# A change to a kernel

A Trainium2 kernel in raw Bass. Each change is traced through the code before it is run; then its result is given, and at the end why.

## The inputs

From the reference program:

~~~python
D_MODEL = 2048
BATCH = 1
SEQ = 1024
DEPTH = 1
DEC_BATCH = 8
DEC_SEQ = 16
PAST_LEN = 2048
CHUNK = 64
D_MIX = D_MODEL
D_GROUP = D_MIX // 4
ATT_HEADS = 8
ATT_DH = D_GROUP // ATT_HEADS
BAND = 8
REL_CLIP = 128
ML_HEADS = 4
ML_DH = D_GROUP // ML_HEADS
CONV_W = 3
S5_GROUP_CH = 16
S5_GROUPS = D_GROUP // S5_GROUP_CH
S5_STATE = 64
NORM_EPS = 1e-6
SPLITS = (D_GROUP,) * 4 + (D_GROUP,) * 5 + (2 * ML_HEADS,) + (D_GROUP,) * 4 + (D_GROUP,) * 2
D_IN = 15 * D_GROUP + 2 * ML_HEADS
kernel_name = "hybrid_streaming_encoder_step"
~~~

The reference program's inputs, by name, type and shape:

~~~text
x_prompt: float32 [1, 1024, 2048]
x_sample: float32 [8, 16, 2048]
cache_attn_k: float32 [1, 8, 512, 8, 64]
cache_attn_v: float32 [1, 8, 512, 8, 64]
state_mlstm_C: float32 [1, 8, 4, 128, 128]
state_mlstm_n: float32 [1, 8, 4, 128]
state_mlstm_m: float32 [1, 8, 4]
state_conv: float32 [1, 8, 2, 512]
state_s5_re: float32 [1, 8, 32, 64]
state_s5_im: float32 [1, 8, 32, 64]
norm_g: float32 [1, 2048]
w_in: float32 [1, 2048, 7688]
w_out: float32 [1, 2048, 2048]
attn_rel_bias: float32 [1, 8, 257]
mlstm_b_if: float32 [1, 8]
conv_w: float32 [1, 3, 512]
s5_A_re: float32 [1, 32, 64]
s5_A_im: float32 [1, 32, 64]
s5_log_dt: float32 [1, 32]
s5_B_re: float32 [1, 32, 64, 16]
s5_B_im: float32 [1, 32, 64, 16]
s5_C_re: float32 [1, 32, 16, 64]
s5_C_im: float32 [1, 32, 16, 64]
s5_D: float32 [1, 512]
s5_w_glu: float32 [1, 512, 512]
s5_b_glu: float32 [1, 512]
final_norm_g: float32 [2048]
~~~

## The kernel

This version passes the check below. Parts that the changes do not touch are left out, as marked.

~~~python
import concourse.bass as bass
from concourse import mybir
from contextlib import ExitStack
D = 2048
NP, NSTR, DT = 1024, 8, 16
NS = NSTR * DT
NT = NP + NS
TT = NT // 128
KT = D // 128
GC = NT // 3
BAND_KEYS = 640
SK = 512 + DT
LC = 8
NCP = NP // LC
NCS = NS // LC
NC = NCP + NCS
# ... lines 17 to 28 left out
def encoder_program(nc, x_all, x_t, w_in_t, w_gate, w_out_t, g_in, g_out, bias_p, bias_s, b_if, m_init,
# ... lines 30 to 39 left out
    ds = bass.ds
# ... lines 41 to 46 left out
    gS5 = dram("s5_gelu", [4, 128, LC * NC])
    kd = dram("s5_kernels", [8, 16, 15 * 16])
    top = ExitStack()
    with top:
        def sem(name):
            return top.enter_context(nc.semaphore(name))
        def sb(stack, name, shape, dt=F):
            return stack.enter_context(nc.sbuf_tensor(name, shape, dt))
# ... lines 55 to 75 left out
        ident = sb(top, "ident", [128, 128])
# ... lines 77 to 83 left out
        PW = sb(top, "PW", [128, 2, LC + 1, 16])
# ... lines 85 to 87 left out
        X = top.enter_context(nc.psum_tensor("X", [128, 5, 512], F))
# ... lines 89 to 142 left out
        st3 = ExitStack()
        kT = [sb(st3, "kT0", [128, 4, 512])]
        vc = sb(st3, "vc", [128, 4, 512])
        kT.append(sb(st3, "kT1", [128, 4, 512]))
        skn = sb(st3, "skn", [128, 4, DT])
        sbias = sb(st3, "sbias", [128, SK])
        sS = sb(st3, "sS", [128, SK])
        sPT = sb(st3, "sPT", [128, 512])
        sPN = sb(st3, "sPN", [DT, 128])
        sq = sb(st3, "sq", [128, 4, NS])
        sz = sb(st3, "sz", [128, 4, NS])
# ... lines 154 to 163 stand in the diff
        Kpad = sb(st4, "Kpad", [128, 2, 15 * 16])
        u8 = sb(st4, "u8", [128, 8, NC])
        Wc = sb(st4, "Wc", [128, 2, 4, LC + 1, 16])
        Vt = sb(st4, "Vt", [128, 2, 4, LC, 16])
        VT = sb(st4, "VT", [128, 2, 4, 128])
        Tz = sb(st4, "Tz", [128, 8, 128])
        T1 = sb(st4, "T1", [128, 8, NC])
        E5 = sb(st4, "E5", [128, 2, 4, NCP + 1])
        XS = sb(st4, "XS", [128, 2, 4, NC])
        BC = sb(st4, "BC", [128, 2, 2, 4, 16])
        w5 = sb(st4, "w5", [128, 4 * (LC + 1) * 16])
# ... lines 175 to 202 left out
        qm = sb(st5f, "qm", [128, NSTR * (128 + DT)])
# ... lines 204 to 220 left out
        cus = sb(st6c, "cus", [128, NSTR, DT + 2])
# ... lines 222 to 229 left out
        for kh in range(2):
# ... lines 231 to 233 left out
        for kh in range(2):
# ... lines 235 to 252 left out
        s_add = sem("s_add")
# ... lines 254 to 260 left out
        y_done = sem("y_done")
        ay_stored = sem("ay_stored")
        ss_in = sem("ss_in")
        kc_in, vc_in = sem("kc_in"), sem("vc_in")
        kq_done = sem("kq_done")
        vt_mm = sem("vt_mm")
        vt_ev = sem("vt_ev")
        vn_in = sem("vn_in")
        ss_mm = sem("ss_mm")
# ... lines 270 to 275 left out
        pt_ev = sem("pt_ev")
        so_mm = sem("so_mm")
        sy_done = sem("sy_done")
# ... lines 279 to 347 left out
        def gemm_segs(step, steps, tiles):
            cuts = steps if isinstance(steps, tuple) else [n * 6 * tiles // steps for n in range(steps + 1)]
            for s in range(cuts[step], cuts[step + 1]):
                yield s // 6, (s % 6) // 3, s % 3
# ... lines 352 to 374 left out
        def head_rows(a):
            return slice(64 * a, 64 * a + 64)
        def input_places(ri, st):
            if st < 3:
                return ((ri, NC * st, slice(0, NC)),)
            if ri == 0:
                return ((2, 0, slice(0, NC)),)
            return ((0, 3 * NC, slice(0, 64)), (1, 3 * NC, slice(64, NC)))
        def output_place(st, a):
            return X[:, (3 if st < 2 else 1) + a, NC * (st % 2):NC * (st % 2) + NC]
# ... lines 385 to 393 left out
        def conv_in(eng, e, own, f):
# ... lines 395 to 404 left out
            own(e.tensor_copy(cso[:, f], cus[:, :, DT:DT + 2]))
        def conv_taps(e, own, f):
            y = conv_y(f)
            outs = (y[:, 0:NP], rows_of_streams(y))
            for j in range(3):
                for o, x in zip(outs, (cub[:, j:j + NP], cus[:, :, j:j + DT])):
# ... lines 411 to 421 left out
        def _(sp):
# ... lines 423 to 425 left out
            def store_u(T, j, evacs=None):
                sp.wait_ge(evac_done, evacs or 3 * T + j + 4)
                if isinstance(T, int) and T <= T_SU(3, 0):
                    sp.dma_start(uT[T].rearrange("p (i n) -> p i n", i=LC)[:, :, GC // LC * j:GC // LC * (j + 1)],
                                 ev[:, j].rearrange("p (i n) -> p i n", i=LC)).then_inc(u_stored[j], 16)
                else:
                    sp.dma_start(uT[T, :, GC * j:GC * j + GC], ev[:, j]).then_inc(u_stored[j], 16)
            def gemm(T, kh, j, more=True, store=True):
                if j == 0 and more:
                    load_w(T + 1, kh)
                if kh == 1 and store:
                    store_u(T, j)
# ... lines 438 to 440 left out
            def gemms(base, step, steps, tiles, last=False):
                for t, kh, j in gemm_segs(step, steps, tiles):
                    gemm(base + t, kh, j, not (last and t == tiles - 1))
# ... lines 444 to 499 left out
            gemms(2, 0, 1, 3)
# ... lines 501 to 504 left out
            sp.dma_start(m_last, gsm[:, 2, :]).then_inc(gt_rows, 16)
            gemms(5, 0, 3, 3)
            gemms(5, 1, 3, 3)
            def load_pair(i):
                sp.wait_ge(s_mm, 8 * i + 1)
                stored(4 + 4 * i + 1)
                sp.dma_start(aq[:, :], uT[4 + 4 * i, :, 0:NP]).then_inc(qk_in, 16)
                sp.dma_start(ak[:, :], uT[5 + 4 * i, :, 0:NP]).then_inc(qk_in, 16)
                sp.wait_ge(s_add, 8 * i + 1)
                sp.dma_start(abias[:, :, :], bias_p[ds(2 * i, 2)].rearrange("h p n -> p h n")).then_inc(ab_in, 16)
                stored(4 + 4 * i + 2)
# ... lines 516 to 522 stand in the diff
                stored(4 + 4 * i + 3)
                sp.dma_start(az[:, :], uT[7 + 4 * i, :, 0:NP]).then_inc(z_in, 16)
                for g in range(8):
                    gemms(8 + 4 * i, g, 8, 4)
                    if g == 3 and last:
                        for n, dst in ((2, sv), (1, sk)):
                            sp.dma_start(dst[:, :, :], uT[T_ATT(0, n):T_ATT(3, n) + 1:4, :, NP:NT].rearrange("i p n -> p i n")).then_inc(ss_in, 16)
                    if g == 6 and not last:
                        sp.wait_ge(tp_mm, 9 * i + 2)
                        load_pair(i + 1)
                    if g == 6 and last:
                        load_keys(0, 0)
                sp.wait_ge(y_done, 8 * i + 9)
# ... lines 536 to 540 left out
            gemms(5, 2, 3, 3)
            with sp.Fori(0, 3) as i:
# ... lines 543 to 548 left out
            for n, dst in ((0, sq), (3, sz)):
                sp.dma_start(dst[:, :, :], uT[T_ATT(0, n):T_ATT(3, n) + 1:4, :, NP:NT].rearrange("i p n -> p i n")).then_inc(ab_in, 16)
            sp.dma_start(sbias[:, :], bias_s).then_inc(ab_in, 16)
            def load_new_values(b, s):
                sp.dma_start(vnew[s][:, :], vN[ds(b * DT, DT), :]).then_inc(vn_in, 16)
            sp.wait_ge(vt_ev, 1)
            sp.dma_start(vN, sv[:, :, :].rearrange("p h n -> p (h n)")).then_inc(vn_in, 16)
            sp.wait_ge(vn_in, 16)
            load_new_values(0, 0)
            def streams(i, last):
                for s in range(2):
                    b = 2 * i + s
                    sp.wait_ge(so_mm, 2 * b + 2)
                    sp.dma_start(vc[:, :, :], v_cache[b].rearrange("(t p) n -> p t n", p=128)).then_inc(vc_in, 16)
                    if not (last and s == 1):
                        sp.wait_ge(vn_in, 16 * b + 32)
                        load_new_values(b + 1, 1 - s)
                    if not (last and s == 1):
                        load_keys(b + 1, 1 - s)
                    sp.dma_start(kv_new[i, s], uT[5 + 4 * i + s, :, 512:NT]).then_inc(kv_out, 16)
                    gemms(24 + 2 * i, s, 2, 2)
            with sp.Fori(0, 3) as i:
                streams(i, False)
            streams(3, True)
            sp.wait_ge(sy_done, 9)
            for i in range(4):
                sp.dma_start(yT[i, :, NP:NT], sz[:, i]).then_inc(ay_stored, 16)
            sp.wait_ge(ay_stored, 144)
            sp.wait_ge(so_mm, 19)
            def load_u8(f):
                for t in range(LC):
                    sp.dma_start(u8[16 * t:16 * t + 16, :, :],
                                 uT[f].rearrange("(h c) (i n) -> i c h n", h=8, i=LC)[LC - 1 - t]).then_inc(u8_in, 16)
            def load_toeplitz(f):
                sp.wait_ge(k5_ev, f + 1)
                for st in range(4):
                    sp.dma_start(kd[2 * st:2 * st + 2].rearrange("a c n -> c a n"),
                                 Kpad[32 * st:32 * st + 16, :, :]).then_inc(kd_out, 16)
                sp.wait_ge(kd_out, 64 * f + 64)
                for t in range(LC):
                    sp.dma_start(Tz[16 * t:16 * t + 16, :, :],
                                 kd.rearrange("h c n -> c h n")[:, :, 16 * t:16 * t + 128]).then_inc(tz_in, 16)
            def store_gelu(f):
                for t in range(LC):
                    sp.dma_start(gS5[f].rearrange("(h c) (i n) -> i c h n", h=8, i=LC)[t],
                                 T1[16 * t:16 * t + 16, :, :]).then_inc(g5_stored, 16)
            def load_bc(f):
                sp.dma_start(BC[:, 0], s5_b[:, :, ds(4 * f, 4), :]).then_inc(bc_in, 16)
                sp.dma_start(BC[:, 1], s5_c[:, :, ds(4 * f, 4), :]).then_inc(bc_in, 16)
            def load_s0(f):
                sp.dma_start(s0[:, :, :, :], s5_s0[:, :, ds(4 * f, 4), :]).then_inc(s5_in, 16)
                sp.dma_start(dD[:, :, :], s5_d[:, f]).then_inc(s5_in, 16)
            def load_chunk(c, s):
                sp.wait_ge(my_done, c + 1)
                sp.dma_start(bc[:, s].rearrange("p k h n -> p (k h) n"),
                             rows[:, :, ds(c * 128, 128)].rearrange("k h n -> (k h) n").unsqueeze(0).broadcast_to([128, 8, 128])).then_inc(mq_in[s], 16)
                for n, heads in enumerate((uT[20:24], uT[24:31:2], uT[25:32:2])):
                    sp.dma_start(mqkv[:, s, n], heads[:, :, ds(c * 128, 128)].rearrange("h p n -> p h n")).then_inc(mq_in[s], 16)
            def s5(f, last):
                sp.wait_ge(t1_done, 3 * f + 3)
                load_u8(f)
                gemms(32 + 3 * f, 0, S5_CUTS[f], 3)
                gemms(32 + 3 * f, 1, S5_CUTS[f], 3)
                load_toeplitz(f)
                for n, (t, kh, j) in enumerate(gemm_segs(2, S5_CUTS[f], 3)):
# ... lines 614 to 616 left out
                    gemm(32 + 3 * f + t, kh, j)
                sp.wait_ge(xs_done, f + 2)
                sp.dma_start(s5_last[:, :, ds(4 * f, 4), :], FO[:, :, :, :]).then_inc(g5_stored, 16)
# ... lines 620 to 623 left out
                if last:
                    first, *others = gemm_segs(3, S5_CUTS[f], 3)
                    gemm(32 + 3 * f + first[0], first[1], first[2])
# ... lines 627 to 629 left out
                    for t, kh, j in others:
                        gemm(32 + 3 * f + t, kh, j)
                else:
                    gemms(32 + 3 * f, 3, S5_CUTS[f], 3)
# ... lines 634 to 637 left out
            def mlstm(i):
                for s in range(2):
                    c = 2 * i + s
                    sp.wait_ge(my_done, c + 2)
                    for n in range(2):
                        sp.dma_start(moz[:, n], uT[32 + n:42 + n:3, :, ds(c * 128, 128)].rearrange("h p n -> p h n")).then_inc(mo_in, 16)
                    load_chunk(c + 1, 1 - s)
                    for u in range(3):
                        gemms(44 + 2 * i, 3 * s + u, 6, 2)
                    sp.wait_ge(my_done, c + 3)
                    sp.dma_start(yT[4:8, :, ds(c * 128, 128)].rearrange("h p n -> p h n"), yb[:, :, :]).then_inc(my_stored, 16)
            with sp.Fori(0, 4) as i:
                mlstm(i)
            def pieces(a, b):
                for T, kh, j in tail_segs(a, b):
                    gemm(T, kh, j, T < NTILES - 1, T < T_CF(3, 0))
# ... lines 654 to 783 left out
        def _(pool):
            g = nc.gpsimd
            for s, n in ((w_split, 2), (half0_mm, 1), (bank_full, 3), (evac_done, 5), (gt_act, 1),
                         (u_stored[0], 16), (u_stored[1], 16), (u_stored[2], 16), (s_mm, 1), (s_add, 1),
                         (tp_mm, 1), (tp_evac, 1), (y_done, 1), (ay_stored, 16), (ss_mm, 1), (so_mm, 3), (sy_done, 1),
# ... lines 789 to 792 left out
            g.memset(ident[:, :], 0.0).then_inc(const_done, 1)
# ... lines 794 to 799 left out
            g.affine_select(out=ident[:, :], in_=ident[:, :], compare_op=ALU.not_equal, fill=1.0, base=0,
# ... lines 801 to 805 left out
            g.affine_select(out=bmask[:, :], in_=bmask[:, :], compare_op=ALU.is_ge, fill=0.0, base=0,
                            pattern=[[-DT, NSTR]], channel_multiplier=1).then_inc(const_done, 1)
# ... lines 808 to 810 left out
            g.affine_select(out=mask_s[:, :].rearrange("p (b t) -> p b t", t=DT),
                            in_=mask_s[:, :].rearrange("p (b t) -> p b t", t=DT), compare_op=ALU.is_ge, fill=NEG,
                            base=0, pattern=[[-DT, NSTR], [0, DT]], channel_multiplier=1).then_inc(const_done, 1)
            g.affine_select(out=bmask[:, :], in_=bmask[:, :], compare_op=ALU.is_ge, fill=0.0, base=DT - 1,
                            pattern=[[DT, NSTR]], channel_multiplier=-1).then_inc(const_done, 1)
# ... lines 816 to 834 left out
            with pool.Fori(3, NTILES) as T:
                split(T)
        @block.tensor
        def _(pe):
            mm = nc.tensor.matmul
            tr = nc.tensor.transpose
            def product(kk, j):
                kh, k = kk // 8, kk % 8
                hs = slice(GC * j, GC * j + GC)
                mm(G[:, j, 0:GC], whi[:, kh, k], hhi[:, kk, hs], start=(kk == 0), stop=False)
                mm(G[:, j, 0:GC], whi[:, kh, k], hlo[:, kk, hs], start=False, stop=False)
                return mm(G[:, j, 0:GC], wlo[:, kh, k], hhi[:, kk, hs], start=False, stop=(kk == 15))
            def gemm(T, kh, j):
                if j == 0:
                    pe.wait_ge(w_split, 2 * T + kh + 3)
                if kh == 0:
                    pe.wait_ge(evac_done, 3 * T + j + 1)
                for k in range(8):
                    last = product(8 * kh + k, j)
                if kh == 1:
                    last.then_inc(bank_full, 1)
                elif j == 2:
                    last.then_inc(half0_mm, 1)
            def gemms(base, step, steps, tiles):
                for t, kh, j in gemm_segs(step, steps, tiles):
                    gemm(base + t, kh, j)
            pe.wait_ge(const_done, 13)
            def spread_rstd(p):
                bank = (None, X[:, 3], X[:, 4], G[:, 1])[p]
                for i in range(3):
                    pe.wait_ge(diag_done, 3 * p + i - 1)
                    last = mm(bank[:, 128 * i:128 * i + 128], ones[:, :], diag[:, i], start=True, stop=True)
                last.then_inc(rb_mm, 1)
            def product1(kk, j):
                kh, k = kk // 8, kk % 8
                hs = slice(GC * j, GC * j + GC)
                mm(X[:, 2 + j, 0:GC], w1hi[:, kh, k], hhi[:, kk, hs], start=(kk == 0), stop=False)
                mm(X[:, 2 + j, 0:GC], w1hi[:, kh, k], hlo[:, kk, hs], start=False, stop=False)
                return mm(X[:, 2 + j, 0:GC], w1lo[:, kh, k], hhi[:, kk, hs], start=False, stop=(kk == 15))
            def gate_products(kk, j):
                gs_ = slice(GC * j, GC * j + GC)
                bank = X[0:16, min(j, 1), 0:GC]
                mm(bank, gx[:, kk], hhi[:, kk, gs_], start=(kk == 0), stop=False)
                return mm(bank, gx[:, kk], hlo[:, kk, gs_], start=False, stop=(kk == KT - 1))
# ... lines 879 to 905 left out
            for t, kh, j in gemm_segs(0, 1, 3):
# ... lines 907 to 909 left out
                gemm(2 + t, kh, j)
            pe.wait_ge(gt_act, GATE_R)
            for t in range(TT):
                last = tr(X[:, t // 5, 96 * (t % 5):96 * (t % 5) + 96], gR[0:96, 128 * t:128 * t + 128],
                          ident[0:96, 0:96])
            last.then_inc(gt_mm, 1)
            pe.wait_ge(gt_dve, GATE_DSEL)
            for t in range(TT):
                tr(X[:, 2, 64 + 4 * t:68 + 4 * t], gA[:, 128 * t:128 * t + 128], ident[0:4, 0:4])
            mm(X[:, 2, 0:64], ones4[:, :], dsel[:, :, :].rearrange("p a b -> p (a b)"), start=True, stop=True).then_inc(gt_mm, 1)
            gemms(5, 0, 1, 3)
            pe.wait_ge(gt_dve, GATE_END)
            def scores(i, g):
# ... lines 923 to 925 left out
                pe.wait_ge(s_add, 8 * i + g + 1)
                first = ak[:, 128 * k0:128 * k0 + min(n, 512)]
# ... lines 928 to 930 left out
                mm(X[:, 0, 0:m], q[0:64], first[0:64], start=True, stop=True)
                last = mm(X[:, 1, 0:m], q[64:128], first[64:128], start=True, stop=True)
                if nk == 5:
                    mm(X[:, 2, 0:128], q[0:64], rest[0:64], start=True, stop=True)
                    last = mm(X[:, 3, 0:128], q[64:128], rest[64:128], start=True, stop=True)
                last.then_inc(s_mm, 1)
            def attention(i, last_pair):
                pe.wait_ge(v_in, 16 * i + 16)
                pe.wait_ge(tp_evac, 9 * i + 1)
                pe.wait_ge(y_done, 8 * i + 1)
                for t in range(8):
                    last = tr(X[:, 3 + t // 4, 128 * (t % 4):128 * (t % 4) + 128], av[:, 128 * t:128 * t + 128], ident[:, :])
                last.then_inc(tp_mm, 1)
                for g in range(8):
                    k0, nk = band(g)
                    tg = list(gemm_segs(g, 8, 4))
# ... lines 947 to 950 left out
                    for t, kh, j in tg[:1]:
                        gemm(8 + 4 * i + t, kh, j)
                    pe.wait_ge(p_done, 8 * i + g + 1)
                    pe.wait_ge(tp_evac, 9 * i + g + 2)
                    pe.wait_ge(y_done, 8 * i + g + 1)
                    if 3 <= g < 7:
                        pe.wait_ge(s_add, 8 * i + g + 3)
                    for h in range(2):
                        for t in range(nk):
                            bk, c0 = pslot(h, t)
                            last = tr(X[:, bk, c0:c0 + 128], aS[:, g % 2, h, 128 * t:128 * t + 128], ident[:, :])
                    last.then_inc(tp_mm, 1)
                    for t, kh, j in tg[1:2]:
                        gemm(8 + 4 * i + t, kh, j)
                    for t, kh, j in tg[2:] if g < 7 else ():
                        gemm(8 + 4 * i + t, kh, j)
                    pe.wait_ge(tp_evac, 9 * i + g + 3)
                    for t in range(nk):
                        for h in range(2):
                            last = mm(X[64 * h:64 * h + 64, 4, 0:128], avn[:, k0 + t, 64 * h:64 * h + 64],
                                      aPT[:, BAND_KEYS * h + 128 * t:BAND_KEYS * h + 128 * t + 128], start=(t == 0), stop=(t == nk - 1))
                    last.then_inc(o_mm, 1)
                    for t, kh, j in tg[2:] if g == 7 else ():
                        gemm(8 + 4 * i + t, kh, j)
            scores(0, 0)
            with pe.Fori(0, 3) as i:
                attention(i, False)
            attention(3, True)
            pe.wait_ge(ss_in, 16)
            pe.wait_ge(y_done, 33)
# ... lines 981 to 1036 stand in the diff
                for ri in range(2):
                    for st in range(4):
                        for a in range(2):
                            last = mm(X[32 * st:32 * st + 32, 3 + a, 0:128], Bb[head_rows(a), ri, st],
                                      Wc[head_rows(a), ri, st, 0:LC].rearrange("p j c -> p (j c)"), start=(ri == 0), stop=(ri == 1))
                last.then_inc(k5_mm, 1)
                pe.wait_ge(ab_done, f + 1)
                for ri in range(2):
                    for st in range(4):
                        last = tr(X[:, ri, 128 * st:128 * st + 128], Vt[:, ri, st].rearrange("p t c -> p (t c)"), ident[:, :])
                    last.then_inc(vt5_mm, 1)
                gemms(32 + 3 * f, 1, S5_CUTS[f], 3)
                pe.wait_ge(vt5_ev, 2 * f + 2)
                pe.wait_ge(u8_in, 128 * f + 128)
                for ri in range(2):
                    for st in range(4):
                        for bank, c0, n in input_places(ri, st):
                            for a in range(2):
                                last = mm(X[head_rows(a), bank, c0:c0 + n.stop - n.start], VT[:, ri, st, head_rows(a)],
                                          u8[:, 2 * st + a, n], start=True, stop=True)
                last.then_inc(x5_mm, 1)
# ... lines 1058 to 1071 stand in the diff
                waits()
                for h in range(4):
                    last = tr(X[:, 3, 128 * h:128 * h + 128], qkv[2][:, h], ident[:, :])
                last.then_inc(vn_mm, 1)
                for h in range(4):
                    last = tr(X[:, 4, 128 * h:128 * h + 128], qkv[1][:, h], ident[:, :])
                last.then_inc(kn_mm, 1)
                for h in range(4):
                    last = mm(X[:, 0, 128 * h:128 * h + 128], qkv[1][:, h], qkv[0][:, h], start=True, stop=True)
                last.then_inc(st_mm, 1)
            with pe.Fori(0, 4) as i:
                for s in range(2):
# ... lines 1084 to 1090 left out
                    gemms(44 + 2 * i, 3 * s, 6, 2)
                    ml_front([mqkv[:, s, n] for n in range(3)], waits)
                    gemms(44 + 2 * i, 3 * s + 1, 6, 2)
# ... lines 1094 to 1096 left out
                    for h in range(4):
                        o = X[:, 2 + h // 2, 129 * (h % 2):129 * (h % 2) + 129]
                        mm(o, q2[:, h], CT[:, h], start=True, stop=False)
                        last = mm(o, WT[:, h], vn1[:, h], start=False, stop=True)
                    pe.wait_ge(wk_done, c + 1)
                    for h in range(4):
                        last = mm(X[:, 4 * (h // 2), 129 * (h % 2):129 * (h % 2) + 129], wsk[:, h], vn1[:, h],
                                  start=True, stop=True)
                    last.then_inc(u_mm, 1)
                    gemms(44 + 2 * i, 3 * s + 2, 6, 2)
                    pe.wait_ge(hn_done, c + 2)
                    for h in range(4):
                        last = tr(X[:, 1, 128 * h:128 * h + 128], hn[:, h], ident[:, :])
# ... lines 1110 to 1115 left out
            def pieces(a, b):
                for T, kh, j in tail_segs(a, b):
                    gemm(T, kh, j)
# ... lines 1119 to 1125 left out
            for h in range(4):
# ... lines 1127 to 1133 left out
                for b in (0, 2, 4, 6, 1, 3, 5, 7):
                    pair = slice(32 * (b // 2), 32 * (b // 2) + 32)
                    mm(o[pair], qm[:, 128 * b + 32 * (b // 2):128 * b + 32 * (b // 2) + 32], ct8[h % 2][:, b], start=(b % 2 == 0), stop=False)
                mm(o, WT[:, h], vn1[:, h], start=False, stop=True).then_inc(tp_done, 1)
# ... lines 1138 to 1140 left out
                mm(X[:, 4, 0:NSTR], wsk[:, h], wsm[:, h], start=True, stop=True).then_inc(cn_mm, 1)
                for r in range(4):
                    two = slice(32 * r, 32 * r + 32)
                    places = ((X[:, 2, 258:386], 0, 1), (X[:, 3, 258:386], 1, 2)) if r == 3 else ((pair_bank(r), 0, 2),)
                    for place, e0, e1 in places:
                        last = mm(place, vn1[two, h, 0:128], wkm[two, e0:e1].rearrange("p e k -> p (e k)"), start=True, stop=True)
# ... lines 1147 to 1151 left out
            for h in range(4):
                last = tr(X[:, 1, 128 * h:128 * h + 128], hn[:, h], ident[:, :])
# ... lines 1154 to 1157 left out
            for f in range(4):
                for j in range(3):
                    pe.wait_ge(sg_done, 3 * f + j + 1)
                    for k in range(4):
                        last = mm(X[:, j, 0:GC], wg[:, k, 128 * f:128 * f + 128], gl[:, k, GC * j:GC * j + GC],
# ... lines 1163 to 1168 left out
            with pe.Fori(0, 3) as t:
                for c in range(4):
                    for kh in range(2):
# ... lines 1172 to 1176 left out
                        for a in range(3):
# ... lines 1178 to 1180 left out
                            for k in range(8):
                                kk = 8 * kh + k
                                ysl = slice(128 * a, 128 * a + 128)
                                mm(o, yhi[kh][:, k, ysl], ohi[kh][:, k], start=(kk == 0), stop=False)
                                mm(o, ylo[kh][:, k, ysl], ohi[kh][:, k], start=False, stop=False)
                                last = mm(o, yhi[kh][:, k, ysl], olo[kh][:, k], start=False, stop=(kk == 15))
# ... lines 1187 to 1191 left out
        def _(act):
            fn = nc.scalar.activation
            def evac(T, kh, j, func, scale=1.0):
                if kh == 1:
                    act.wait_ge(bank_full, 3 * T + j + 4)
                    act.wait_ge(u_stored[j], 16 * T + 16)
                    fn(ev[:, j], G[:, j, 0:GC], func, scale=scale).then_inc(evac_done, 1)
            def evacs(base, step, steps, funcs):
                for t, kh, j in gemm_segs(step, steps, len(funcs)):
                    evac(base + t, kh, j, *funcs[t])
            COPY, SILU, SIGM = (ACT.Copy,), (ACT.Silu,), (ACT.Sigmoid,)
# ... lines 1203 to 1208 left out
            def spread_rstd(p):
                bank = (None, X[:, 3], X[:, 4], G[:, 1])[p]
                act.wait_ge(rb_mm, p)
                fn(Rb[p], bank[:, 0:GC], ACT.Copy).then_inc(hhi_done, 1)
            def copy_gates(j):
                act.wait_ge(gt_mm, j + 1)
                fn(gE[:, GC * j:GC * j + GC], X[0:16, 1, 0:GC], ACT.Copy).then_inc(gt_act, 1)
            def high_w0(kh):
                act.wait_ge(wraw[kh], 16)
                fn(whi[:, kh], wr[:, kh], ACT.Copy).then_inc(whi_done, 1)
            def high_w1(kh):
                act.wait_ge(wraw[kh], 32)
                fn(w1hi[:, kh], w1r[:, kh], ACT.Copy).then_inc(whi_done, 1)
            def evac_su_bank(T, j, bank, full):
                act.wait_ge(bank_full, full)
                act.wait_ge(u_stored[j], 16 * T + 16)
                fn(ev[:, j].rearrange("p (i n) -> p n i", i=LC), bank[:, 0:GC].rearrange("p (n i) -> p n i", i=LC),
                   ACT.Copy).then_inc(evac_done, 1)
# ... lines 1227 to 1229 left out
            def evac_tile(T, func):
                for kh in range(2):
                    for j in range(3):
                        evac(T, kh, j, func)
            act.wait_ge(const_done, 7)
            fn(stat[:, 2, 0:1], ident[:, 0:1], ACT.Sqrt)
            high_w0(0)
            for n in range(4 * KT):
# ... lines 1238 to 1242 left out
                fn(hhi[:, k, GC * j:GC * j + GC], x_lo[:, k, GC * j:GC * j + GC], ACT.Copy).then_inc(hhi_done, 1)
# ... lines 1244 to 1263 left out
                if n == 3 * KT + 6:
                    act.wait_ge(half0_mm, 3)
                    act.wait_ge(wraw[0], 48)
                    fn(whi[:, 0], wr[:, 0], ACT.Copy).then_inc(whi_done, 1)
# ... lines 1268 to 1272 left out
            fn(gB[:, :], gA[:, :], ACT.Exp, scale=-1.0).then_inc(gt_act, 1)
# ... lines 1274 to 1278 left out
            fn(gR[32:36, :], gM[:, :], ACT.Exp, scale=-1.0).then_inc(gt_act, 1)
# ... lines 1280 to 1286 left out
            fn(s5k[:, 0], sm[:, 1], ACT.Exp, scale=float(LC)).then_inc(s5a, 1)
            evac_tile(4, ACT.Copy)
# ... lines 1289 to 1301 left out
            def attention(i, last_pair):
                for src, dst in ((k_cache, k_shift), (v_cache, v_shift)):
                    act.dma_start(dst[ds(2 * i, 2)].rearrange("b r n -> r b n"),
                                  src[ds(2 * i, 2), DT:512, :].rearrange("b r n -> r b n")).then_inc(outs_done, 16)
                act.wait_ge(tp_mm, 9 * i + 2)
                fn(avn[:, :, :].rearrange("p a n -> p (a n)"), X[:, 3:5, :].rearrange("p a n -> p (a n)"), ACT.Copy).then_inc(tp_evac, 1)
                for g in range(8):
                    nk = band(g)[1]
                    T, kh = 8 + 4 * i + g // 2, g % 2
                    func = ACT.Silu if g // 2 == 3 and not last_pair else ACT.Copy
# ... lines 1312 to 1315 left out
                    evac(T, kh, 0, func)
                    act.wait_ge(tp_mm, 9 * i + g + 3)
                    pT = aPT[:, :].rearrange("p (h n) -> p h n", h=2)
                    m = 128 * min(nk, 4)
                    last = fn(pT[:, :, 0:m], X[:, 3:5, 0:m], ACT.Copy)
                    if nk == 5:
                        last = fn(pT[:, :, 512:640], X[:, 2, 0:256].rearrange("p (h n) -> p h n", h=2), ACT.Copy)
                    last.then_inc(tp_evac, 1)
                    evac(T, kh, 1, func)
                    evac(T, kh, 2, func)
            exps(0, 0)
            with act.Fori(0, 3) as i:
                attention(i, False)
# ... lines 1329 to 1348 stand in the diff
                    act.wait_ge(vt5_mm, 2 * f + ri + 1)
                    fn(VT[:, ri].rearrange("p s n -> p (s n)"), X[:, ri], ACT.Copy).then_inc(vt5_ev, 1)
                evacs(32 + 3 * f, 1, S5_CUTS[f], [SIGM, SILU, SILU])
                evacs(32 + 3 * f, 2, S5_CUTS[f], [SIGM, SILU, SILU])
                by_head = T1[:, :, :].rearrange("p (s a) n -> p s a n", a=2)
                act.wait_ge(y5_mm, f + 1)
                for a in range(2):
                    fn(by_head[:, 0:2, a], X[:, 3 + a, 0:2 * NC].rearrange("p (s n) -> p s n", s=2), ACT.Gelu_apprx_tanh).then_inc(t1_done, 1)
                fn(by_head[:, 2:4], X[:, 1:3, 0:2 * NC].rearrange("p a (s n) -> p s a n", s=2), ACT.Gelu_apprx_tanh).then_inc(t1_done, 1)
                evacs(32 + 3 * f, 3, S5_CUTS[f], [SIGM, SILU, SILU])
            with act.Fori(0, 4) as i:
                for s in range(2):
# ... lines 1361 to 1363 left out
                    fn(vn1[:, :, 0:128], X[:, 3].rearrange("p (h n) -> p h n", h=4), ACT.Copy).then_inc(vn_done, 1)
# ... lines 1365 to 1368 left out
            def pieces(a, b):
                for T, kh, j in tail_segs(a, b):
                    evac(T, kh, j, ACT.Copy)
            pieces(0, 1)
            act.wait_ge(vn_mm, 9)
            fn(vn1[:, :, 0:128], X[:, 3].rearrange("p (h n) -> p h n", h=4), ACT.Copy).then_inc(vn_done, 1)
# ... lines 1375 to 1390 left out
            def evac_conv(T, j, after):
                act.wait_ge(bank_full, 3 * T + j + 4)
                act.wait_ge(zero_done, after)
                fn(cv[:, 2, GC * j:GC * j + GC], G[:, j, 0:GC], ACT.Copy).then_inc(evac_done, 1)
            for j in range(3):
                evac_conv(T_CF(3, 0), j, conv_read(2))
            def high_y(t, ps):
                for p in ps:
# ... lines 1399 to 1403 left out
                    fn(ypart(yhi, p), yraw(p), ACT.Copy).then_inc(yhi_done, 1)
            def high_w(t, c, kh):
                for p in range(4 * kh, 4 * kh + 4):
# ... lines 1407 to 1411 left out
                    fn(ohi[kh][:, 2 * (p % 4):2 * (p % 4) + 2], orw[:, p % 4], ACT.Copy).then_inc(ohi_done, 1)
# ... lines 1413 to 1425 left out
            for t in range(3):
                for c in range(4):
# ... lines 1428 to 1431 left out
                    for a in range(3):
# ... lines 1433 to 1442 left out
                        elif c == 3:
                            act.wait_ge(ms_done, TT + 6 * t + 2 * a + 2)
                            act.wait_ge(oq_done, 34 + 2 * a)
                            fn(fst[:, a, 6:7], fst[:, a, 3:4], ACT.Sqrt, scale=1.0 / D, bias=fst[:, a, 5:6]).then_inc(rms_done, 1)
                            act.wait_ge(rstd_done, TT + 3 * t + a + 1)
                            own = LAST_COLUMNS[0]
                            fn(fo[:, a, own], fo[:, a, own], ACT.Copy, scale=fst[:, a, 7:8]).then_inc(oq_done, 1)
        @block.vector
        def _(dve):
# ... lines 1452 to 1460 left out
            def spread(t):
                rstd(t)
                dve.wait_ge(rstd_done, t + 1)
                tsc(diag[:, t % 3], ident[:, :], stat[:, 3, t:t + 1], None, MUL).then_inc(diag_done, 1)
# ... lines 1465 to 1470 left out
            def scaled_bank(T, bank):
                dve.wait_ge(bank_full, 4 + T)
                dve.wait_ge(u_stored[0], 16 * T + 16)
                by_step = lambda a: a[:, 0:GC].rearrange("p (n i) -> p n i", i=LC)
                tt(ev[:, 0].rearrange("p (i n) -> p n i", i=LC), by_step(bank), by_step(Rb[3]), MUL).then_inc(block0_scaled, 1)
# ... lines 1476 to 1532 left out
            g(v.memset(gK[:, NP:NT:DT], 0.0))
# ... lines 1534 to 1536 left out
            g(tt(gsm[:, 3, 8:16], gF[:, NP:NT:DT], gsm[:, 0, 8:16], ADD))
            g(tt(gsm[:, 4, 8:16], gsm[:, 3, 8:16], gI[:, NP:NT:DT], MAX))
            g(tt(gA[:, :], gI[:, :], gB[:, :], SUB))
            g(cp(gI[:, NP:NT:DT], gsm[:, 4, 8:16]))
            g(v.memset(gF[:, NP:NT:DT], NEG))
# ... lines 1542 to 1545 left out
            g(cp(gsm[:, 2, 8:16], gM[:, NP + DT - 1:NT:DT]))
            g(cp(gsm[:, 1, 0:8], gB[:, 127:NP:128]))
            g(cp(gsm[:, 1, 8:16], gB[:, NP + DT - 1:NT:DT]))
            g(tt(gB[:, :], gB[:, :], gM[:, :], SUB))
            assert g.count == GATE_ROWS, g.count
            def per_chunk(out, a, small):
                for sl, n, so in ((slice(0, NP), 128, slice(0, 8)), (slice(NP, NT), DT, slice(8, 16))):
# ... lines 1553 to 1580 left out
            c5(tsc(sm[:, 2], sm[:, 5], float(LC), None, MUL))
# ... lines 1582 to 1621 left out
            def add_max(i, g):
# ... lines 1623 to 1633 left out
                last.then_inc(s_add, 1)
                dve.wait_ge(s_add, 8 * i + g + 2)
# ... lines 1636 to 1644 left out
            def attention(i, last_pair):
                for g in range(8):
# ... lines 1647 to 1657 left out
                    tt(az[:, qs], X[:, 4, 0:128], az[:, qs], MUL).then_inc(y_done, 1)
            add_max(0, 0)
            normalise(0, 0)
            with dve.Fori(0, 3) as i:
                attention(i, False)
            attention(3, True)
            dve.wait_ge(ss_in, 32)
            v.memset(qblk[:, :, :], 0.0).then_inc(zero_done, 1)
            dve.wait_ge(zero_done, 1)
            def stream_operands(b):
                bs = ds(b * DT, DT)
# ... lines 1669 to 1678 stand in the diff
                    v.reduce_max(sst[:, 0:1], sS[:, :], AX, negate=True).then_inc(ss_max, 1)
                    dve.wait_ge(ss_e, b + 1)
                    v.reciprocal(sst[:, 2:3], sst[:, 1:2]).then_inc(ss_r, 1)
                    dve.wait_ge(ss_r, b + 1)
# ... lines 1683 to 1697 stand in the diff
            with dve.Fori(0, 4) as f:
                c5 = Chain(dve, s5c, S5_PREP + f * S5_STEPS)
                st4s = ds(4 * f, 4)
                dve.wait_ge(bc_in, 32 * f + 32)
                c5(tsc(BC[:, 1, 1], BC[:, 1, 1], -1.0, None, MUL))
                w = w5[:, 0:64].rearrange("p (s c) -> p s c", s=4)
                Bs = [Bb[:, n, :, 0:16] for n in range(2)]
                co_re, co_im = (s5k[:, n, st4s].unsqueeze(2).broadcast_to([128, 4, 16]) for n in (1, 2))
                c5(tt(Bs[0], BC[:, 0, 0], co_re, MUL))
                c5(tt(w, BC[:, 0, 1], co_im, MUL))
# ... lines 1708 to 1738 left out
                powers(Wc, LC + 1, [BC[:, 1, n] for n in range(2)], ADD, SUB).then_inc(ca_done, 1)
                dve.wait_ge(ca_done, f + 2)
                powers(Vt, LC, Bs, SUB, ADD).then_inc(ab_done, 1)
# ... lines 1742 to 1757 left out
                for n in range(2):
                    for st in range(4):
                        r8 = s5k[:, 0, ds(4 * f + st, 1)]
                        c5(v.tensor_tensor_scan(Vb[:, n, st], r8.broadcast_to([128, NCP]), Va[:, n, st], 0.0, MUL, ADD))
                after = XS[:, :, :, 1:NCP + 1]
                c5(v.memset(XS[:, :, :, 0:1], 0.0))
# ... lines 1764 to 1767 left out
                c5(cp(FO[:, :, :, 8], XS[:, :, :, NCP]))
                A8 = [PW[:, n:n + 1, LC, st4s].unsqueeze(3).broadcast_to([128, 2, 4, 8]) for n in range(2)]
                c5(cp(XS[:, :, :, NCP:NC:2], s0[:, :, :, :]))
                for step in range(2):
                    src = XS[:, :, :, NCP + step:NC:2]
# ... lines 1773 to 1776 left out
                    dst = XS[:, :, :, NCP + 1:NC:2] if step == 0 else FO[:, :, :, 0:8]
# ... lines 1778 to 1788 left out
            def ml_gates(c, s, mask):
                for h in range(4):
                    last = stt(EM[:, h], bc[:, s, 0, h], col[:, ds(c, 1), 2, h], mask[:, :], ADD, ADD)
# ... lines 1792 to 1800 left out
            def ml_norm(c, d2, h_out):
# ... lines 1802 to 1804 left out
                floor = col[:, ds(c, 1), 0].rearrange("p o (a h) -> p (o a) h", a=2)
# ... lines 1806 to 1812 left out
            with dve.Fori(0, 4) as i:
                for s in range(2):
# ... lines 1815 to 1819 left out
                    ml_mid(c,
                           lambda kx: tt(wsk[:, :, :], kx, col[:, ds(c, 1), 1].rearrange("p o h -> p (o h)").unsqueeze(2).broadcast_to([128, 4, 128]), MUL),
                           WT[:, :, :], EM[:, :, :])
                    dve.wait_ge(u_mm, c + 1)
                    for h in range(4):
                        last = stt(CT[:, h], CT[:, h], dec[:, h, ds(c, 1)],
# ... lines 1826 to 1847 left out
            def spread_head(h):
# ... lines 1849 to 1852 left out
                cp(qm[:, :].rearrange("p (b n) -> p b n", b=NSTR)[:, :, 0:DT],
# ... lines 1854 to 1856 left out
            for h in range(4):
# ... lines 1858 to 1864 left out
                first, third = (cnat[:, s, b:b + n].rearrange("p b k -> p (b k)") for b, n in ((0, 4), (4, 2)))
                tt(first.rearrange("p (a n) -> p a n", a=2), first.rearrange("p (a n) -> p a n", a=2), X[:, 0:2, 0:256], ADD)
# ... lines 1867 to 1877 left out
            def glu(f):
# ... lines 1879 to 1883 left out
                zn = z.rearrange("p (n i) -> p n i", i=LC)
                tt(zn, zn, gsg[:, :].rearrange("p (i n) -> p n i", i=LC), MUL).then_inc(gy_done, 1)
# ... lines 1886 to 1968 left out
S5_CUTS = ((0, 8, 10, 18, 18), (0, 4, 6, 15, 18), (0, 4, 6, 15, 18), (0, 4, 6, 15, 18))
# ... lines 1970 to 1974 left out
_OUTS = [("y_all", (NT, D)), ("kv_new", (4, 2, 128, 640)), ("k_shift", (NSTR, 512 - DT, 512)),
# ... lines 1976 to 2051 left out
~~~

## The check

Each version is built for the chip and then run in the instruction-level simulator with its race detector on. The run must end, and the outputs must be finite and agree with the reference within bounds. A version can fail by a data race, a semaphore race, a deadlock, NaN or inf, wrong values, a read of memory that it has not written, or a refusal by the build. The simulator fills memory that was never written with NaN and refuses most reads of bytes that still belong to an earlier tile.

## Change 1, to the kernel above

~~~diff
--- before.py
+++ after.py
@@ -154,10 +154,10 @@
         qblk = sb(st3, "qblk", [128, 4, 32])
         vnew = [sb(st3, "vnew0", [DT, 512]), sb(st3, "vnew1", [DT, 512])]
         sst = sb(st3, "sst", [128, 4])
-        sb(st3, "rest_of_st2", [128, 212])
+        sO = sb(st3, "sO", [128, 128])
+        sb(st3, "rest_of_st2", [128, 84])
         sk = sb(st3, "sk", [128, 4, NS])
         sv = sb(st3, "sv", [128, 4, NS])
-        sO = sS[:, 0:128]
         st3.close()
         st4 = ExitStack()
         Bb = sb(st4, "Bb", [128, 2, 4, 32])
@@ -516,7 +516,7 @@
                 sp.dma_start(av[:, :], uT[6 + 4 * i, :, 0:NP]).then_inc(v_in, 16)
             def load_keys(b, s):
                 sp.wait_ge(s_mm, 33)
-                sp.wait_ge(ss_mm, b)
+                sp.wait_ge(ss_mm, b + 1)
                 sp.dma_start(kT[s][:, :, :], k_cache_t[b]).then_inc(kc_in, 16)
             def attention(i, last):
                 sp.wait_ge(ay_stored, 16 * i + 16)
@@ -981,56 +981,60 @@
             for hp in range(4):
                 last = tr(X[:, 4, 128 * hp:128 * hp + 128], sv[:, hp], ident[:, :])
             last.then_inc(vt_mm, 1)
+            def stream_values(b, s):
+                pe.wait_ge(vc_in, 16 * b + 16)
+                pe.wait_ge(vt_ev, 1)
+                pe.wait_ge(vn_in, 16 * b + 32)
+                pe.wait_ge(pt_ev, 3 * b + 2)
+                for t in range(4):
+                    for hp in range(4):
+                        mm(X[32 * hp:32 * hp + 32, 4, 0:128], sPT[:, 128 * t + 32 * hp:128 * t + 32 * hp + 32],
+                           vc[:, t, 128 * hp:128 * hp + 128], start=(t == 0), stop=False)
+                for hp in range(4):
+                    last = mm(X[32 * hp:32 * hp + 32, 4, 0:128], sPN[:, 32 * hp:32 * hp + 32],
+                              vnew[s][:, 128 * hp:128 * hp + 128], start=False, stop=True)
+                last.then_inc(so_mm, 1)
             def turn_result(b):
                 pe.wait_ge(pt_ev, 3 * b + 3)
-                tr(X[:, 2, 0:128], sO, ident[:, :]).then_inc(so_mm, 1)
+                tr(X[:, 0, 0:128], sO[:, :], ident[:, :]).then_inc(so_mm, 1)
             def streams(i, first):
                 for s in range(2):
                     b = 2 * i + s
                     tg = list(gemm_segs(s, 2, 2))
-                    for t, kh, j in tg[:1]:
-                        gemm(24 + 2 * i + t, kh, j)
-                    pe.wait_ge(s_add, 33)
-                    pe.wait_ge(y_done, 33)
-                    for t, kh, j in tg[1:2]:
-                        gemm(24 + 2 * i + t, kh, j)
+                    if first and s == 0:
+                        gemm(24, tg[0][1], tg[0][2])
+                        pe.wait_ge(s_add, 33)
+                        pe.wait_ge(y_done, 33)
+                    else:
+                        stream_values(b - 1, 1 - s)
+                    if not first:
+                        pe.wait_ge(sy_done, b)
                     pe.wait_ge(kc_in, 16 * b + 16)
                     pe.wait_ge(kq_done, 3 * b + 3)
-                    if not (first and s == 0):
-                        turn_result(b - 1)
                     for hp in range(4):
                         mm(X2[32 * hp:32 * hp + 32, 0:512], qblk[:, hp], kT[s][:, hp, :], start=True, stop=True)
                     for hp in range(4):
                         last = mm(X2[32 * hp:32 * hp + 32, 512:SK], qblk[:, hp], skn[:, hp], start=True, stop=True)
                     last.then_inc(ss_mm, 1)
-                    for t, kh, j in tg[2:4]:
+                    for t, kh, j in tg[1 if first and s == 0 else 0:3]:
                         gemm(24 + 2 * i + t, kh, j)
                     pe.wait_ge(ss_p, b + 1)
                     for t in range(4):
                         tr(X[:, 2, 128 * t:128 * t + 128], sS[:, 128 * t:128 * t + 128], ident[:, :])
                     tr(X[0:DT, 3, 0:128], sS[:, 512:SK], ident[:, :]).then_inc(pt_mm, 1)
-                    pe.wait_ge(vc_in, 16 * b + 16)
-                    pe.wait_ge(vt_ev, 1)
-                    pe.wait_ge(vn_in, 16 * b + 32)
-                    for t, kh, j in tg[4:5]:
-                        gemm(24 + 2 * i + t, kh, j)
-                    pe.wait_ge(pt_ev, 3 * b + 2)
-                    for t in range(4):
-                        for hp in range(4):
-                            mm(X[32 * hp:32 * hp + 32, 4, 0:128], sPT[:, 128 * t + 32 * hp:128 * t + 32 * hp + 32],
-                               vc[:, t, 128 * hp:128 * hp + 128], start=(t == 0), stop=False)
-                    for hp in range(4):
-                        last = mm(X[32 * hp:32 * hp + 32, 4, 0:128], sPN[:, 32 * hp:32 * hp + 32],
-                                  vnew[s][:, 128 * hp:128 * hp + 128], start=False, stop=True)
-                    last.then_inc(so_mm, 1)
-                    for t, kh, j in tg[5:6]:
+                    if not (first and s == 0):
+                        turn_result(b - 1)
+                    for t, kh, j in tg[3:6]:
                         gemm(24 + 2 * i + t, kh, j)
             streams(0, True)
             with pe.Fori(1, 4) as i:
                 streams(i, False)
-            turn_result(7)
+            stream_values(7, 1)
             for f in range(4):
-                gemms(32 + 3 * f, 0, S5_CUTS[f], 3)
+                for n, (t, kh, j) in enumerate(gemm_segs(0, S5_CUTS[f], 3)):
+                    gemm(32 + 3 * f + t, kh, j)
+                    if f == 0 and n == 0:
+                        turn_result(7)
                 pe.wait_ge(sy_done, 9)
                 pe.wait_ge(t1_done, 3 * f + 3)
                 pe.wait_ge(ca_done, f + 2)
@@ -1058,14 +1062,14 @@
                 gemms(32 + 3 * f, 2, S5_CUTS[f], 3)
                 pe.wait_ge(xs_done, f + 2)
                 pe.wait_ge(tz_in, 128 * f + 128)
-                for group in ((0, 2), (1, 3)):
-                    for st in group:
+                for st in (0, 2, 1, 3):
+                    for a in range(2):
+                        mm(output_place(st, a), Tz[:, 2 * st + a], u8[:, 2 * st + a], start=(st % 2 == 0), stop=False)
+                for st in (0, 2, 1, 3):
+                    for ri in range(2):
                         for a in range(2):
-                            mm(output_place(st, a), Tz[:, 2 * st + a], u8[:, 2 * st + a], start=True, stop=False)
-                        for ri in range(2):
-                            for a in range(2):
-                                last = mm(output_place(st, a), Wc[head_rows(a), ri, st, 1:LC + 1].rearrange("p j c -> p (j c)"),
-                                          XS[head_rows(a), ri, st], start=False, stop=(ri == 1))
+                            last = mm(output_place(st, a), Wc[head_rows(a), ri, st, 1:LC + 1].rearrange("p j c -> p (j c)"),
+                                      XS[head_rows(a), ri, st], start=False, stop=(ri == 1))
                 last.then_inc(y5_mm, 1)
                 gemms(32 + 3 * f, 3, S5_CUTS[f], 3)
             def ml_front(qkv, waits):
@@ -1329,20 +1333,26 @@
             attention(3, True)
             act.wait_ge(vt_mm, 1)
             fn(sv[:, :, :].rearrange("p h n -> p (h n)"), X[:, 4], ACT.Copy).then_inc(vt_ev, 1)
-            with act.Fori(0, 4) as i:
+            def stream_result(b):
+                act.wait_ge(so_mm, 2 * b + 4)
+                fn(sO[:, :], X[:, 4, 0:128], ACT.Copy).then_inc(pt_ev, 1)
+            def streams(i, first):
                 for s in range(2):
                     b = 2 * i + s
+                    if not (first and s == 0):
+                        stream_result(b - 1)
                     act.wait_ge(ss_max, b + 1)
                     fn(sS[:, :], sS[:, :], ACT.Exp, bias=sst[:, 0:1], accum_out=sst[:, 1:2]).then_inc(ss_e, 1)
                     act.wait_ge(pt_mm, b + 1)
                     fn(sPT[:, :], X[:, 2], ACT.Copy).then_inc(pt_ev, 1)
                     fn(sPN[:, :], X[0:DT, 3, 0:128], ACT.Copy).then_inc(pt_ev, 1)
                     scale = (128 ** -0.5, 1.0)[s]
-                    evac(24 + 2 * i + s, 1, 0, ACT.Copy, scale)
-                    act.wait_ge(so_mm, 2 * b + 4)
-                    fn(sO, X[:, 4, 0:128], ACT.Copy).then_inc(pt_ev, 1)
-                    evac(24 + 2 * i + s, 1, 1, ACT.Copy, scale)
-                    evac(24 + 2 * i + s, 1, 2, ACT.Copy, scale)
+                    for j in range(3):
+                        evac(24 + 2 * i + s, 1, j, ACT.Copy, scale)
+            streams(0, True)
+            with act.Fori(1, 4) as i:
+                streams(i, False)
+            stream_result(7)
             for f in range(4):
                 evacs(32 + 3 * f, 0, S5_CUTS[f], [SIGM, SILU, SILU])
                 for ri in range(2):
@@ -1669,10 +1679,15 @@
                 cp(skn[:, :, :], sk[:, :, bs]).then_inc(kq_done, 1)
                 cp(qblk[0:64, :, 0:DT], sq[0:64, :, bs]).then_inc(kq_done, 1)
                 cp(qblk[64:128, :, DT:2 * DT], sq[64:128, :, bs]).then_inc(kq_done, 1)
-            def streams(i, last):
+            def stream_gate(b):
+                bs = ds(b * DT, DT)
+                dve.wait_ge(so_mm, 2 * b + 5)
+                o = X[:, 0, 0:128].rearrange("p (h n) -> p h n", h=4)
+                tt(sz[0:64, :, bs], o[0:64, :, 0:DT], sz[0:64, :, bs], MUL)
+                tt(sz[64:128, :, bs], o[64:128, :, DT:2 * DT], sz[64:128, :, bs], MUL).then_inc(sy_done, 1)
+            def streams(i, first, last):
                 for s in range(2):
                     b = 2 * i + s
-                    bs = ds(b * DT, DT)
                     dve.wait_ge(ss_mm, b + 2)
                     stt(sS[:, :], X2[:, 0:SK], 0.125, sbias[:, :], MUL, ADD).then_inc(ss_add, 1)
                     dve.wait_ge(ss_add, b + 1)
@@ -1683,15 +1698,15 @@
                     tsc(sS[:, :], sS[:, :], sst[:, 2:3], None, MUL).then_inc(ss_p, 1)
                     if not (last and s == 1):
                         stream_operands(b + 1)
-                    dve.wait_ge(so_mm, 2 * b + 5)
-                    o = X[:, 2, 0:128].rearrange("p (h n) -> p h n", h=4)
-                    tt(sz[0:64, :, bs], o[0:64, :, 0:DT], sz[0:64, :, bs], MUL)
-                    tt(sz[64:128, :, bs], o[64:128, :, DT:2 * DT], sz[64:128, :, bs], MUL).then_inc(sy_done, 1)
+                    if not (first and s == 0):
+                        stream_gate(b - 1)
             dve.wait_ge(ab_in, 112)
             stream_operands(0)
-            with dve.Fori(0, 3) as i:
-                streams(i, False)
-            streams(3, True)
+            streams(0, True, False)
+            with dve.Fori(1, 3) as i:
+                streams(i, False, False)
+            streams(3, False, True)
+            stream_gate(7)
             v.memset(Bb[:, :, :, :], 0.0)
             v.memset(Kpad[:, :, :], 0.0).then_inc(zero_done, 1)
             dve.wait_ge(zero_done, 2)
~~~

### Trace

**Step 1, the hunks in order.**
- Buffers: `sO` leaves its alias in `sS` and becomes [128,128]; the filler drops from 212 to 84.
- `load_keys`: the `ss_mm` threshold goes from b to b+1.
- PE streams: `stream_values(b-1)` moves to the start of stream b. `turn_result(b-1)` moves behind stream b's transposes and targets `X[:, 0, 0:128]` instead of bank 2. A wait `sy_done >= b` is added for i >= 1. The gemm pieces are regrouped.
- PE after the loop: `stream_values(7, 1)`, then `turn_result(7)` after the first gemm piece of f=0.
- PE S5: the Tz products go first for all st, with `start=(st % 2 == 0)`.
- ACT: `stream_result(b-1)` opens stream b, and one trails the loop.
- DVE: `stream_gate(b-1)` closes stream b, and `stream_gate(7)` trails.

**Step 2, space and shape of `sO`.** 128 + 84 = 212, so every later buffer keeps its address. ACT's first write of `sO` follows `so_mm >= 4`, which PE's `y_done` wait of 33 precedes, so the pair attention is over. ACT's write for b follows `so_mm >= 2b+4`, which comes from values(b), issued after turn(b-1) on PE. The Trainium skill's TensorE page says matmuls complete in program order, so the old `sO` has been read.

**Step 3, do the `so_mm` counts still alternate?** Pool primes it to 3. PE now issues values(0) giving 4 and turn(0) giving 5 in stream 1, values(1) giving 6 and turn(1) giving 7 in stream 2, and at the end values(7) giving 18 and turn(7) giving 19. ACT waits 2b+4 (4 .. 18), DVE 2b+5 (5 .. 19), and sp 2b+2 before reloading `vc` (b=1: 4, values(0) done). All agree.

**Step 4, `pt_ev`.** ACT in stream 0 gives 1 and 2. Stream 1 gives 3 (result 0), then 4 and 5. Stream 2 starts with 6. Values(b) waits 3b+2: 2, 5, .., 23. Turn(b) waits 3b+3: 3, .., 24. One engine increments, in order, so each count has one meaning.

**Step 5, DMA loads.** `load_keys(0,0)` waits `ss_mm >= 1`, which is primed. `load_keys(b+1, 1-s)` waits b+2, reached by scores(b), so `kT[1-s]`, read by scores(b-1), is free and key loads do not overlap. The new values for b+1 go to `vnew[1-s]`, read by values(b-1), after sp's `so_mm >= 2b+2`. Each such load also first waits for `vn_in` to hold the earlier one.

**Step 6, can the new order deadlock?** Scores(b) need values(b-1), whose `vc` load sp issued in stream b-1, and the keys issued there as well. They need `sy_done >= b`, which is gate(b-2) in DVE's stream b-1, and that waits turn(b-2) in PE's stream b-1. Turn(b-1) needs `pt_ev` 3b from the head of ACT's stream b. ACT's evacs of stream b follow only the transposes, not values(b). For the last, PE's gemm(32,0,0) waits `evac_done >= 97`, from evac(31,0), ahead of `stream_result(7)`. Its weights were requested in sp's gemm(31,0,0). No cycle appears in the printed lines. The body of `load_w` is left out.

**Step 7, gemm pieces.** Stream 0 runs piece 0, then 1:3, then 3:6. The others run 0:3 and 3:6. Six each, and kh=1 stays last, matching ACT's three evacs. Complete.

**Step 8, banks 2, 3 and 4.** Transposes of b write banks 2 and 3 after values(b-1) waited `pt_ev >= 3b-1`, so ACT's copies of b-1 are finished. Bank 4: values(b-1) waits the same count, which lies after result(b-2) at 3b-3. The first use also waits `vt_ev`. Nothing is left open here.

**Step 9, bank 0 inside the loop.** Scores(b) write bank 0 while gate(b-2) might still be reading `X[:, 0, 0:128]`. Gate(k) brings `sy_done` to k+2, and the wait is `sy_done >= b`, i.e. k = b-2. At b=2 that is 2, gate(0); at b=7 it is 7, gate(5). Stream 1 has no earlier gate. Then turn(b-1) overwrites bank 0: DVE's score read finished before `ss_p >= b+1`, which PE waited. The loop holds.

**Step 10, bank 0 after the loop.** Turn(6) runs in PE's stream 7 and gate(6) reads bank 0 in DVE's stream 7, bringing `sy_done` to 8. There are no scores(8), so their wait `sy_done >= 8` never appears. Does anything else order gate(6) before `turn_result(7)`, which writes `X[:, 0, 0:128]`?

PE's waits between turn(6) and turn(7):
- the gemm wait on `w_split`;
- `vc_in >= 128`, `vt_ev >= 1`, `vn_in >= 144`, `pt_ev >= 23`;
- for gemm(32,0,0), `w_split >= 67` and `evac_done >= 97`;
- `pt_ev >= 24`.

ACT's side: result(7) waits `so_mm >= 18`, from PE itself. Its last wait on DVE is `ss_max >= 8`, before gate(6) in DVE order. sp's side in stream 7: `so_mm >= 16` and stores that follow ACT's evacs. DVE's last signal before gate(6) is `ss_p` for b=7, and after it only `sy_done`. PE's next `sy_done` wait is `pe.wait_ge(sy_done, 9)`, placed after turn(7). The splitting is Pool's; its body is left out, but DVE's stream 7 gives no signal after gate(6) except `sy_done`, and a shared Pool loop has no visible reason to wait for it.

So DVE's two `tt` reads for b=6 and PE's write for b=7 touch the same bytes and bank with no edge. Before the change, the gate of b-1 preceded the score read of b on DVE, so `ss_p` carried the order; moving the gate behind `ss_p` removed it.

**Step 11, a timing view of the same pair.** Three gemm pieces, values(7) and another gemm piece separate turn(6) from turn(7), so values would usually be right. The missing order remains, and the PSUM page of the Trainium skill asks for semaphore guards by bank × quadrant between engines.

**Step 12, S5 flags.** With NC=144, st 0 and 1 share bank 3+a at columns 0 and 144, and st 2 and 3 share bank 1+a. The start at st 0 and 2 clears the bank's bits over all 128 partitions. The st 1 and 3 products then find clear bits and overwrite; going by these bits alone, all later ones add. By the skill's PSUM page this is the legal idiom of one `first_mm` for two column-disjoint groups.

**Step 13, hand-over to S5.** DVE's memset of `Bb` follows gate(7), hence turn(7). `load_u8` follows `so_mm >= 19`, and PE's S5 products follow `sy_done >= 9`. These close.

**Step 14, weighing.** The fault found is bank 0 between gate(6) on DVE and turn(7) on PE, present on every schedule as a missing order. The forecast is that the race detector reports it before outputs are compared. The remaining doubt is an edge through unseen lines, or a detector that only notices close overlap.

Verdict before the run: it fails with a data race (chance of passing: 15 in 100).

### Result

The version failed with a data race.

~~~text
PsumBankConflict: PSUM bank conflict (core 0): PE WRITE(X) and the earlier DVE READ(X) both use PSUM bank 3, partitions 0-31, and nothing orders them: the earlier instruction is DVE instruction #537 and engine PE is only synchronized with DVE instructions through #536.
Prior Instruction I-12632 : DVE TensorTensor wait:S[so_mm]>=17 out=[dt.float32@sz_set+96:[[512, 64], [128, 4], [1, 16]]] in=[dt.float32@X_set:[[2560, 64], [32, 4], [1, 16]], dt.float32@sz_set+96:[[512, 64], [128, 4], [1, 16]]] op=AluOpType.mult 
Current Instruction I-5775 :  PE Matmult wait:S[pt_ev]>=24 out=[dt.float32@X_set:[[2560, 128], [1, 128]]] in=[dt.float32@ident_set:[[128, 128], [1, 128]], dt.float32@sO_set:[[128, 128], [1, 128]]] start_tensor_calc=True stop_tensor_calc=True is_transpose=True tile_size=(128, 128) tile_position=(0, 0)  update:S[so_mm]++1
~~~

## Why change 1 failed

Another version passed the same check. Against the failing version:

~~~diff
--- before.py
+++ after.py
@@ -1034,6 +1034,7 @@
                 for n, (t, kh, j) in enumerate(gemm_segs(0, S5_CUTS[f], 3)):
                     gemm(32 + 3 * f + t, kh, j)
                     if f == 0 and n == 0:
+                        pe.wait_ge(sy_done, 8)
                         turn_result(7)
                 pe.wait_ge(sy_done, 9)
                 pe.wait_ge(t1_done, 3 * f + 3)
@@ -1062,14 +1063,14 @@
                 gemms(32 + 3 * f, 2, S5_CUTS[f], 3)
                 pe.wait_ge(xs_done, f + 2)
                 pe.wait_ge(tz_in, 128 * f + 128)
-                for st in (0, 2, 1, 3):
-                    for a in range(2):
-                        mm(output_place(st, a), Tz[:, 2 * st + a], u8[:, 2 * st + a], start=(st % 2 == 0), stop=False)
-                for st in (0, 2, 1, 3):
-                    for ri in range(2):
+                for group in ((0, 2), (1, 3)):
+                    for st in group:
                         for a in range(2):
-                            last = mm(output_place(st, a), Wc[head_rows(a), ri, st, 1:LC + 1].rearrange("p j c -> p (j c)"),
-                                      XS[head_rows(a), ri, st], start=False, stop=(ri == 1))
+                            mm(output_place(st, a), Tz[:, 2 * st + a], u8[:, 2 * st + a], start=True, stop=False)
+                        for ri in range(2):
+                            for a in range(2):
+                                last = mm(output_place(st, a), Wc[head_rows(a), ri, st, 1:LC + 1].rearrange("p j c -> p (j c)"),
+                                          XS[head_rows(a), ri, st], start=False, stop=(ri == 1))
                 last.then_inc(y5_mm, 1)
                 gemms(32 + 3 * f, 3, S5_CUTS[f], 3)
             def ml_front(qkv, waits):
~~~

The message pairs two instructions. The DVE read waits `so_mm` >= 17, which is 2·6+5, so it is the first `tt` of `stream_gate(6)` (`sz` offset 96 = 6·16). The PE write waits `pt_ev` >= 24, which is 3·7+3, so it is `turn_result(7)`. Both use `X[:, 0, 0:128]`, reported as bank 3.

The change puts `stream_gate(b - 1)` after `ss_p` of stream b. Gate(6) therefore follows the last DVE signal that PE waits for before `turn_result(7)`, and only `sy_done` reports it. Inside the loop `pe.wait_ge(sy_done, b)` guards bank 0, but its last value is 7, gate(5). PE waits for `sy_done` 9 only after `turn_result(7)`.

In the passing kernel each gate stood at the end of its own stream. Gate(6) thus preceded stream 7's `ss_p`, which PE awaited before its last turn.

`pe.wait_ge(sy_done, 8)` cures it. Pool primes 1 and gates 0 to 6 add seven, so 8 means that gate(6) is complete. The restored S5 order has no part in this.

The deciding rule comes from the message ("nothing orders them") and the PSUM page, which asks for guards by bank × quadrant. On a chip an overlap would raise `PSUM_COLLISION`. The gemm and value work in between makes overlap unlikely, but nothing excludes it (not run).

The trace in hindsight. The forecast was right, and by the true cause. Step 10 decided it: gate(6) brings `sy_done` to 8, no later scores wait for that value, and `turn_result(7)` waits only `pt_ev` 24. The message's 17 and 24 confirm the pair. 

The result settles step 10's doubt about the left-out Pool body: no hidden edge exists. Steps 6 and 10 rested partly on left-out lines (`load_w`, `split`). Step 12's S5 flags agree with the PSUM page, but no run shows them, since the passing version restores the old order. The passing version does support the other steps on the streams.

To carry over. When a consumer is delayed by one stage in a software pipeline, check the drain after the loop: a wait at the next iteration's head that protected the shared PSUM bank does not exist for the last reuse.
